# A change to a kernel

A Trainium2 kernel in raw Bass. Each change is traced through the code before it is run; then its result is given, and at the end why.

## The inputs

From the reference program:

~~~python
D_MODEL = 1024
BATCH = 1
SEQ = 512
DEPTH = 1
DEC_BATCH = 1
DEC_SEQ = 64
PAST_LEN = 1024
CHUNK = 64
D_MIX = D_MODEL
D_POOL = D_MIX // 2
POOL_WINDOWS = (2, 4, 8, 16)
N_POOL_GROUPS = len(POOL_WINDOWS)
POOL_GROUP_W = D_POOL // N_POOL_GROUPS
POOL_HIST = max(POOL_WINDOWS) - 1
D_FOX = D_MIX - D_POOL
FOX_HEADS = 8
FOX_HEAD_DIM = D_FOX // FOX_HEADS
Q_BLOCK = 128
N_MEM = 256
MEM_HEADS = 4
MEM_HEAD_DIM = D_MODEL // MEM_HEADS
D_FF = ((8 * D_MODEL // 3 + 127) // 128) * 128
CONV_W = 3
D_IN = D_POOL + 3 * D_FOX + FOX_HEADS
FORGET_BIAS = 3.0
EPS = 1e-6
kernel_name = 'hybrid_pool_fox_stream_encoder_step'
_drawn_inputs = setup_inputs
def setup_inputs(seed: int = 0) -> dict:
    key = jax.random.key(seed)
    ks = jax.random.split(key, 32)
    f32 = jnp.float32
    nrm = lambda k, shape, s: jax.random.normal(k, shape, f32) * s
    inp = {
        'x_prompt': nrm(ks[0], (BATCH, SEQ, D_MODEL), 1.0),
        'x_sample': nrm(ks[1], (DEC_BATCH, DEC_SEQ, D_MODEL), 1.0),
        'cache_fox_k': nrm(ks[2], (DEPTH, DEC_BATCH, PAST_LEN, FOX_HEADS, FOX_HEAD_DIM), 1.0),
        'cache_fox_v': nrm(ks[3], (DEPTH, DEC_BATCH, PAST_LEN, FOX_HEADS, FOX_HEAD_DIM), 1.0),
        'cache_fox_logf': jax.nn.log_sigmoid(FORGET_BIAS + nrm(ks[4], (DEPTH, DEC_BATCH, PAST_LEN, FOX_HEADS), 1.0)),
        'state_pool': nrm(ks[5], (DEPTH, DEC_BATCH, POOL_HIST, D_POOL), 1.0),
        'state_ffn_conv': nrm(ks[6], (DEPTH, DEC_BATCH, CONV_W - 1, D_FF), 1.0),
        'cache_mem_k': nrm(ks[7], (DEPTH, DEC_BATCH, N_MEM, MEM_HEADS, MEM_HEAD_DIM), 1.0),
        'cache_mem_v': nrm(ks[8], (DEPTH, DEC_BATCH, N_MEM, MEM_HEADS, MEM_HEAD_DIM), 1.0),
        'mem_prompt': nrm(ks[9], (BATCH, N_MEM, D_MODEL), 1.0),
        'g_mix': 1.0 + nrm(ks[10], (DEPTH, D_MODEL), 0.05),
        'w_in': nrm(ks[11], (DEPTH, D_MODEL, D_IN), D_MODEL ** -0.5),
        'b_f': FORGET_BIAS + nrm(ks[12], (DEPTH, FOX_HEADS), 0.5),
        'w_pool': nrm(ks[13], (DEPTH, N_POOL_GROUPS, POOL_GROUP_W, POOL_GROUP_W), POOL_GROUP_W ** -0.5),
        'pool_scale': 1.0 + nrm(ks[14], (DEPTH, D_POOL), 0.1),
        'w_o': nrm(ks[15], (DEPTH, D_MIX, D_MODEL), D_MIX ** -0.5),
        'g_xq': 1.0 + nrm(ks[16], (DEPTH, D_MODEL), 0.05),
        'g_mkv': 1.0 + nrm(ks[17], (DEPTH, D_MODEL), 0.05),
        'w_mq': nrm(ks[18], (DEPTH, D_MODEL, D_MODEL), D_MODEL ** -0.5),
        'w_mk': nrm(ks[19], (DEPTH, D_MODEL, D_MODEL), D_MODEL ** -0.5),
        'w_mv': nrm(ks[20], (DEPTH, D_MODEL, D_MODEL), D_MODEL ** -0.5),
        'w_mo': nrm(ks[21], (DEPTH, D_MODEL, D_MODEL), D_MODEL ** -0.5),
        'g_ffn': 1.0 + nrm(ks[22], (DEPTH, D_MODEL), 0.05),
        'w_up': nrm(ks[23], (DEPTH, D_MODEL, 2 * D_FF), D_MODEL ** -0.5),
        'conv_w': nrm(ks[24], (DEPTH, CONV_W, D_FF), CONV_W ** -0.5),
        'conv_b': nrm(ks[25], (DEPTH, D_FF), 0.01),
        'w_down': nrm(ks[26], (DEPTH, D_FF, D_MODEL), D_FF ** -0.5),
        'g_final': 1.0 + nrm(ks[27], (D_MODEL,), 0.05),
    }
    return inp
def setup_inputs(seed=0):
    import zlib
    import numpy as np
    out = dict(_drawn_inputs(seed))
    spreads = {}
    factors = {'cache_fox_logf': 3.535, 'g_xq': 8.0, 'conv_b': 8.0}
    for name, (base, spread) in spreads.items():
        noise = np.random.default_rng([zlib.crc32(name.encode()), seed]).standard_normal(out[name].shape)
        drawn = base * np.exp(spread * noise) if base else spread * noise
        out[name] = __import__('jax').numpy.asarray(drawn.astype(out[name].dtype))
    for name, factor in factors.items():
        out[name] = (out[name] * factor).astype(out[name].dtype)
    return out
~~~

## The kernel

This version passes the check below. Parts that the changes do not touch are left out, as marked.

~~~python
from contextlib import ExitStack
import concourse.bass as bass
from concourse import mybir
from concourse.alu_op_type import AluOpType as ALU
ACT = mybir.ActivationFunctionType
F32 = mybir.dt.float32
F32R = mybir.dt.float32r
X = mybir.AxisListType.X
P = 128
EPS = 1e-6
MASKED = -1e30
DMA_SCRATCH = 3072
class Tally:
    def __init__(self, sem):
        self.sem, self.now = sem, 0
# ... lines 16 to 18 left out
def build(nc, a, o):
    TP, D = a["x_prompt"].shape[1:]
    TS = a["x_sample"].shape[1]
    T = TP + TS
    H = T // 2
    KT = D // P
    PAST, HEADS, DH = a["cache_fox_k"].shape[2:]
    DFOX = HEADS * DH
    PAIRS = HEADS // 2
# ... lines 28 to 33 left out
    NT = TP // P
    CT = PAST // P
    KEYS = PAST + TS
# ... lines 37 to 42 left out
    W_V, W_QK, W_U, W_O, W_MK, W_MV, W_MQ, W_MO = 0, 4, 12, 16, 24, 32, 40, 48
    A_QK, A_U, A_O, A_MQ, A_MO = 0, 8, 16, 24, 32
    W_UP, W_DOWN, A_UP, A_DOWN = [], [], [], []
    w_all, a_all = 56, 40
    for _, nf in CHUNKS:
# ... lines 48 to 70 left out
    def fill_units(s):
        return range(UNIT_AT[s], UNIT_AT[s + 1]) if s < len(UNITS) else ()
# ... lines 73 to 77 left out
    decay_s_dram = nc.dram_tensor("decay_sample", (HEADS, KEYS), F32, kind="Internal").ap()
    ctx = ExitStack()
    with ctx:
# ... lines 81 to 94 left out
        w_hi = [place(f"w_hi{s}", [P, D], F32R) for s in range(2)]
        w_lo = [place(f"w_lo{s}", [P, D], F32R) for s in range(2)]
        flat_a = [place(f"a_{s}", [P, KT * T + P - TS], F32R) for s in ("hi", "lo")]
        a_hi, a_lo = (x[:, 0:KT * T].rearrange("p (k t) -> p k t", k=KT) for x in flat_a)
# ... lines 99 to 117 left out
        stat = place("stat", [P, 64])
# ... lines 119 to 132 left out
        own_both = place("own_both", [TS, HEADS, 2, DH], F32R)
# ... lines 134 to 136 left out
        k_hi = place("k_hi", [P, 2, T], F32R)
        k_lo = place("k_lo", [P, 2, T], F32R)
        k_new = place("k_new", [P, PAIRS, T])
# ... lines 140 to 161 left out
        log_s = place("log_s", [HEADS, KEYS])
        ones_row = place("ones_row", [HEADS, KEYS])
        cum_p = place("cum_p", [HEADS, TP])
        cum_s = place("cum_s", [HEADS, KEYS])
# ... lines 166 to 177 left out
        vs_sum = place("vs_sum", [TS, DFOX])
# ... lines 179 to 255 left out
        ps = [ctx.enter_context(nc.psum_tensor(f"ps{n}", [P, 2, 512], F32)) for n in range(4)]
        ACC, SC, OB = ps[0:2], ps[2], ps[3]
        TB = [ps[1][:, 0], ps[1][:, 1]]
        def sem(name):
            return ctx.enter_context(nc.semaphore(name))
        weight_landed = [sem("weight_landed0"), sem("weight_landed1")]
        weight_hi_ready, weight_lo_ready, weight_used = sem("weight_hi_ready"), sem("weight_lo_ready"), sem("weight_used")
        acc_free = sem("acc_free")
        half_done, half_hi_ready, half_free = sem("half_done"), sem("half_hi_ready"), sem("half_free")
# ... lines 265 to 279 left out
        weight_high_used = sem("weight_high_used")
        hs_hi_ready = sem("hs_hi_ready")
        vs_ready, vs_low, gate_low = sem("vs_ready"), sem("vs_low"), sem("gate_low")
        v_copied, v_free = sem("v_copied"), sem("v_free")
# ... lines 284 to 297 stand in the diff
        pv_done, o_hi_ready, o_free = sem("pv_done"), sem("o_hi_ready"), sem("o_free")
        vc_hi_ready, vc_ready = sem("vc_hi_ready"), sem("vc_ready")
        misc_landed, mem_landed = sem("misc_landed"), sem("mem_landed")
        wp_landed, wp_hi_ready, wp_ready = sem("wp_landed"), sem("wp_hi_ready"), sem("wp_ready")
# ... lines 302 to 329 left out
        def halves(acc):
            return acc[:, :, 0:H]
        def by_half(x):
            return x.rearrange("p (h t) -> p h t", h=2)
# ... lines 334 to 337 left out
        def project(slot, x_hi, x_lo, acc, feature_tiles, total, ready=None, late=1, first=0, last=None):
            last = total - 1 if last is None else last
            for k in feature_tiles:
# ... lines 341 to 343 left out
                for w, x in ((w_hi, x_hi), (w_hi, x_lo), (w_lo, x_hi)):
                    for h in range(2):
                        mm = nc.tensor.matmul(acc[:, h, 0:H], w[slot][:, c], x[:, k, h * H:h * H + H],
                                              start=(k == first and w is w_hi and x is x_hi),
                                              stop=(k == last and w is w_lo))
            if feature_tiles[-1] == last:
                mm.then_inc(weight_used, 1)
# ... lines 351 to 356 left out
        def round_weights(eng, n, slot, late=False):
            fewer = 16 * MEMORY_EARLY if late or (isinstance(n, int) and n >= W_MQ) else 0
            eng.wait_ge(weight_landed[slot], (n // 2) * 16 + 16 - fewer if isinstance(n, int) else n * 8 + (16 - 8 * slot - fewer))
            if not isinstance(n, int) or n >= 2:
                eng.wait_ge(weight_used, n - 1)
            nc.scalar.activation(w_hi[slot][:], w_raw[slot][:], ACT.Copy).then_inc(weight_hi_ready, 1)
        def rest_of_weights(eng, n, slot):
            eng.wait_ge(weight_hi_ready, n + 1)
            nc.vector.tensor_tensor(w_lo[slot][:], w_raw[slot][:], w_hi[slot][:].bitcast(F32),
                                    ALU.subtract).then_inc(weight_lo_ready, 1)
        def minus(out, x, hi):
            return nc.vector.tensor_tensor(out, x, hi, ALU.subtract)
        def scaled_minus(out, x, scale, hi):
            return nc.vector.scalar_tensor_tensor(out, x, scale, hi, ALU.mult, ALU.subtract)
        def f32(x):
            return x.bitcast(F32)
# ... lines 373 to 415 left out
        def half_task(i):
            n, half = W_QK + 2 + i // 2, i % 2
            return n, half, (n - W_QK) // 2, (n - W_QK) % 2
# ... lines 419 to 424 left out
        def hi_slots(x):
            return x[..., 1, :]
        def lo_slots(x):
            return x[..., 0, :]
        def by_head(x):
            return x.rearrange("p (h d) -> p h d", d=DH)
# ... lines 431 to 445 left out
        U_ORDER = [3, 2, 1, 0]
# ... lines 447 to 511 left out
        def _(sp):
# ... lines 513 to 526 left out
            def load(n, slot, source, shape=None):
                if not isinstance(n, int) or n >= 2:
                    sp.wait_ge(weight_lo_ready, n - 1)
# ... lines 530 to 555 left out
            for i in range(2 * KT):
                w = (a["w_mk"][0] if i < KT else a["w_mv"][0])[i % KT * P:i % KT * P + P, :]
                if i == 4:
                    sp.wait_ge(weight_used, W_O + KT)
                elif i != 5:
                    sp.wait_ge(weight_lo_ready, W_MK + i - (1 if i < 4 else 3))
                raw, landed, _ = memory_raw(i)
# ... lines 563 to 576 left out
        def _(pool):
# ... lines 578 to 584 left out
            nc.gpsimd.memset(stat[:], 1.0).then_inc(early_ready, 1)
# ... lines 586 to 606 left out
            nc.gpsimd.affine_select(out=causal[:], in_=causal[:], compare_op=ALU.is_ge, fill=MASKED, base=0,
                                    pattern=[[-1, P]], channel_multiplier=1).then_inc(masks_ready, 1)
            for t in range(16):
                nc.gpsimd.memset(early_count[:, t:t + 1], 1.0 / (t + 1))
            pool.wait_ge(cols_turned, 2)
            nc.gpsimd.memset(u_all[:, :, 0:NHIST], 0.0).then_inc(masks_ready, 1)
# ... lines 613 to 622 stand in the diff
                if j >= 1:
                    pool.wait_ge(scores_taken, ENTRIES * (j - 1) + NT * (h + 1))
                row = decay_p_dram[2 * j + h:2 * j + h + 1, :]
                pool.dma_start(decay_p[:, h, ROW:ROW + NT, :].rearrange("p c q -> p (c q)"),
                               row.partition_broadcast(P)).then_inc(decay_landed[h], 16)
            def expand_decay(j, h):
                pool.wait_ge(decay_landed[h], 16 * (j + 1))
                runs = decay_p[:, h]
                for t in (1, 2):
                    nc.gpsimd.tensor_copy(runs[:, RUN[t]:RUN[t] + t, :], runs[:, ROW:ROW + t, :])
                nc.gpsimd.tensor_tensor(runs[:, 0:ROW:NT - 1, :], runs[:, ROW:ROW + NT - 1, :],
                                        causal[:].unsqueeze(1).to_broadcast([P, NT - 1, P]), ALU.add)
                last = runs[:, ROW + NT - 1, :]
                nc.gpsimd.tensor_tensor(last, last, causal[:], ALU.add).then_inc(decay_ready[h], 1)
            def weights_low(n):
                pool.wait_ge(weight_hi_ready, n + 1)
                pool.wait_ge(weight_lo_ready, n)
# ... lines 640 to 642 left out
                ins.then_inc(weight_lo_ready, 1)
# ... lines 644 to 662 left out
            def load_sample(j):
                if j >= 1:
                    pool.wait_ge(scores_taken, ENTRIES * j)
                for h in range(2):
                    row = decay_s_dram[2 * j + h:2 * j + h + 1, :]
                    pool.dma_start(decay_s[h * DH:h * DH + DH, :], row.partition_broadcast(DH)).then_inc(decay_s_landed, 16)
# ... lines 669 to 675 left out
                if j >= 1:
                    pool.wait_ge(vc_ready, j)
                pool.dma_start(vc_raw[:], a["cache_fox_v"][0, 0, :, heads, :].rearrange("(c p) h d -> p c (h d)", p=P)).then_inc(cache_v_landed, 16)
            load_decay(0, 0)
# ... lines 680 to 688 stand in the diff
                    weights_low(W_QK + 2 * j + 3)
                    mask_sample(j)
                if j + 1 < PAIRS:
# ... lines 692 to 696 left out
                if j + 1 < PAIRS:
                    load_cache_v(j + 1)
                    weights_low(W_QK + 2 * j + 4)
                    expand_decay(j + 1, 0)
# ... lines 701 to 704 left out
            pool.wait_ge(acc_free, A_U + 1)
            window(nc.gpsimd, U_ORDER[0], after, sums_of(0)).then_inc(window_ready, 1)
            pool.wait_ge(turn_done, TURN[("P", N_ENTRIES - 4)] + 1)
            pool.wait_ge(acc_free, A_U + 2)
# ... lines 709 to 711 left out
            pool.wait_ge(weight_used, W_O)
# ... lines 713 to 721 left out
            pool.wait_ge(weight_used, W_O + KT)
# ... lines 723 to 732 left out
            pool.wait_ge(acc_free, A_UP[0])
# ... lines 734 to 738 left out
        def _(act):
# ... lines 740 to 743 left out
            def copy(out, x, scale=1.0):
                return nc.scalar.activation(out, x, ACT.Copy, scale=scale)
            act.wait_ge(early_ready, 2)
            nc.scalar.activation(stat[:, 60:61], stat[:, 61:62], ACT.Sqrt)
            def squares_of(t):
# ... lines 749 to 752 left out
                nc.scalar.activation(square[0:r, :], x_tok[0:r, t, :], ACT.Square,
                                     accum_out=stat[0:r, t:t + 1]).then_inc(x_squared, 1)
            def turned_hi(k):
                act.wait_ge(h_turned, k + 1)
                copy(a_hi[:, k, 0:TP], turn_bank(k), g_mix[:, k:k + 1]).then_inc(h_hi_ready, 1)
# ... lines 758 to 760 left out
            def normed_high(k):
                act.wait_ge(weight_used, k // 2 + 1)
                act.wait_ge(normed_made, k + 1)
                copy(a_hi[:, k, :], normed[:, k % 2, :]).then_inc(normed_hi, 1)
# ... lines 765 to 770 left out
            copy(w_hi[0][:, 0:DFOX], w_raw[0][:, 0:DFOX]).then_inc(weight_first_hi, 1)
            turned_hi(1)
            act.wait_ge(weight_landed[0], 16)
            copy(w_hi[0][:, DFOX:2 * DFOX], w_raw[0][:, DFOX:2 * DFOX]).then_inc(weight_hi_ready, 1)
# ... lines 775 to 811 left out
            for t in range(NT):
                bank, scale = ACC[t // 2][:, t % 2], stat[:, 48 + t:49 + t]
                copy(hi_slots(v_both[:, t]), by_head(bank), scale)
                copy(v_out[:, t, :], bank, scale).then_inc(v_copied, 1)
# ... lines 816 to 822 left out
            scale = stat[0:TS, 48 + NT:49 + NT]
            copy(hi_slots(own_both[:]), by_head(vs_sum[:]), scale)
            copy(v_out[0:TS, NT, :], vs_sum[:], scale).then_inc(v_copied, 1)
            def finish_q(j):
                n, b, acc = W_QK + 2 * j, j % 2, ACC[0]
                act.wait_ge(weight_used, n + 1)
                if j >= 2:
                    act.wait_ge(scores_done, ENTRIES * (j - 1))
                copy(by_half(q_hi[0:DH, b, 0:T]), halves(acc[0:DH]), QSCALE)
                for d, x in second_head(q_hi[DH:P, b], acc[DH:P]):
                    ins = copy(d, x, QSCALE)
                ins.then_inc(qk_hi_ready, 1)
# ... lines 835 to 842 stand in the diff
                    return
                b, acc = j % 2, ACC[0]
                if half == 0:
                    act.wait_ge(half_done, i // 2 + 1)
                else:
                    act.wait_ge(weight_used, n + 1)
                if keys:
                    c = slice(half * H, half * H + H)
                    copy(k_hi[:, b, c], acc[:, half, 0:H])
                    ins = copy(k_new[:, j, c], acc[:, half, 0:H])
                else:
                    if j >= 2:
                        act.wait_ge(scores_done, ENTRIES * (j - 1))
                    for d, x in query_pieces(q_hi[:, b], acc, half):
                        ins = copy(d, x, QSCALE)
                ins.then_inc(half_hi_ready, 1)
            round_weights(act, 6, 0)
            finish_q(0)
            finish_k(0)
            round_weights(act, 7, 1)
            def exponentials(s):
                j, e = divmod(s, ENTRIES)
                if e < 2 * NT:
                    act.wait_ge(scores_taken, s + 1)
                    p = prob_p[:, prompt_slot(s), 0:keys_of(e)]
                    nc.scalar.activation(p, p, ACT.Exp, bias=fox_stat[:, s, 0:1], scale=-1.0,
                                         accum_out=fox_stat[:, s, 1:2]).then_inc(exp_done, 1)
                elif e == ENTRIES - 1:
# ... lines 871 to 873 left out
            for s in range(STEPS):
# ... lines 875 to 877 left out
                if e == 6 and j < PAIRS:
# ... lines 879 to 881 left out
                    copy(hi_slots(vc_both[:]), vc_raw[:].rearrange("p c (h d) -> p (c h) d", h=2)).then_inc(vc_hi_ready, 1)
# ... lines 883 to 917 left out
            def pool_result(n):
                g = U_ORDER[n]
                act.wait_ge(pool_done, n + 1)
                copy(by_half(b_hi[:, g, :]), halves(pool_bank(n)), pool_scale[:, g:g + 1]).then_inc(pool_hi_ready, 1)
# ... lines 922 to 962 left out
            def root(n, bank):
                act.wait_ge(mean_done, n)
                nc.scalar.activation(by_half(inv_rms[:]), bank[:, :, 0:H], ACT.Sqrt, bias=eps[:]).then_inc(root_done, 1)
            residual_steps(W_O, 0, 1)
            def memory_weights(i):
                raw, landed, count = memory_raw(i)
                act.wait_ge(landed, count)
                act.wait_ge(weight_lo_ready, W_MK + i - 1)
                act.wait_ge(weight_high_used, i - 1)
                copy(w_hi[i % 2][:], raw[:]).then_inc(weight_hi_ready, 1)
# ... lines 973 to 984 left out
            act.wait_ge(weight_used, W_MK + KT)
# ... lines 986 to 998 left out
            act.wait_ge(weight_used, W_MV + KT)
            for t in range(MT):
                copy(mv_hi[:, 0, t, :].rearrange("p (b c) -> p b c", b=2), ACC[t][:], stat[:, 20 + t:21 + t]).then_inc(kv_hi, 1)
            act.wait_ge(stored, 16 * 9)
            act.wait_ge(mk_turned, 4)
            for t in range(MT):
                act.wait_ge(kv_lo, t + 1)
                kept(t, ACC[t]).then_inc(kv_out, 1)
            def queries(k):
                act.wait_ge(acc_free, A_MQ + 1 + k)
# ... lines 1009 to 1021 left out
            def turned_hi(m):
# ... lines 1023 to 1025 left out
                else:
                    copy(mpt_hi[:], ACC[1][:]).then_inc(mt_hi, 1)
# ... lines 1028 to 1082 left out
            for t in range(NT + 1):
                r = P if t < NT else TS
                act.wait_ge(y_turned, t + 1)
                nc.scalar.activation(y_junk[0:r, :].rearrange("p (b c) -> p b c", b=2), final_bank(t)[0:r], ACT.Square,
                                     accum_out=stat[0:r, 40 + t:41 + t]).then_inc(y_squared, 1)
# ... lines 1088 to 1091 left out
        def _(dve):
            link = Tally(dve_link)
            add, mult, sub = ALU.add, ALU.mult, ALU.subtract
# ... lines 1095 to 1098 left out
            def turned_lo(k):
                dve.wait_ge(h_hi_ready, k + 1)
                scaled_minus(a_lo[:, k, 0:TP], turn_bank(k), g_mix[:, k:k + 1], f32(a_hi[:, k, 0:TP])).then_inc(h_lo_ready, 1)
            def normed_value(k):
                if k >= 2:
                    dve.wait_ge(normed_ready, k - 1)
                nc.vector.scalar_tensor_tensor(normed[:, k % 2, :], x_keep[:, k, :], g_mix[:, k:k + 1], inv_rms[:], mult,
                                               mult).then_inc(normed_made, 1)
            def normed_low(k):
                dve.wait_ge(normed_hi, k + 1)
                minus(a_lo[:, k, :], normed[:, k % 2, :], f32(a_hi[:, k, :])).then_inc(normed_ready, 1)
# ... lines 1110 to 1114 left out
            minus(w_lo[0][:, 0:DFOX], w_raw[0][:, 0:DFOX], f32(w_hi[0][:, 0:DFOX])).then_inc(weight_first_lo, 1)
            turned_lo(1)
            dve.wait_ge(hs_turned, 1)
            nc.vector.tensor_tensor(x_gained_s[:], SC[:, 0].rearrange("p (k t) -> p k t", k=KT),
                                    g_mix.unsqueeze(2).to_broadcast([P, KT, TS]), mult).then_inc(hs_gained, 1)
            dve.wait_ge(weight_hi_ready, 1)
            minus(w_lo[0][:, DFOX:2 * DFOX], w_raw[0][:, DFOX:2 * DFOX], f32(w_hi[0][:, DFOX:2 * DFOX])).then_inc(weight_lo_ready, 1)
# ... lines 1122 to 1138 left out
            nc.vector.reciprocal(stat[:, 48:48 + NT + 1], stat[:, 8:8 + NT + 1]).then_inc(x_scale, 1)
# ... lines 1140 to 1174 left out
            dve.wait_ge(weight_used, 4)
            nc.vector.tensor_copy(vs_sum[:], SC[TS:P, 0]).then_inc(vs_low, 1)
            dve.wait_ge(vs_low, 1)
            nc.vector.tensor_tensor(vs_sum[:], vs_sum[:], SC[0:TS, 0], add).then_inc(vs_ready, 1)
            def value_low(t):
                dve.wait_ge(v_copied, t + 1)
                scaled_minus(lo_slots(v_both[:, t]), by_head(ACC[t // 2][:, t % 2]), stat[:, 48 + t:49 + t],
                             f32(hi_slots(v_both[:, t]))).then_inc(v_free, 1)
# ... lines 1183 to 1185 left out
            nc.vector.tensor_copy(by_half(z[:]), OB[GATE_LO:GATE_LO + HEADS, :, 0:H]).then_inc(gate_low, 1)
            dve.wait_ge(gate_low, 1)
            nc.vector.scalar_tensor_tensor(by_half(z[:]), OB[0:HEADS, :, 0:H], b_f[:], by_half(z[:]), add,
# ... lines 1189 to 1191 left out
            rest_of_weights(dve, 5, 1)
            value_low(2)
            value_low(3)
            after(nc.vector.memset(ones_row[:], 1.0))
            dve.wait_ge(gate_act, 1)
            after(minus(logf[:], z_min[:], z_abs[:]))
            dve.wait_ge(gate_done, 2)
            nc.vector.tensor_copy(log_s[:, 0:PAST].rearrange("h (b t) -> h b t", b=2), SC[0:HEADS]).then_inc(gate_dve, 1)
# ... lines 1200 to 1209 stand in the diff
                scaled_minus(by_half(q_lo[0:DH, b, 0:T]), halves(acc[0:DH]), QSCALE, by_half(f32(q_hi[0:DH, b, 0:T])))
                for (d, x), (hi, _) in zip(second_head(q_lo[DH:P, b], acc[DH:P]), second_head(q_hi[DH:P, b], acc[DH:P])):
                    ins = scaled_minus(d, x, QSCALE, f32(hi))
                ins.then_inc(acc_free, 1)
            def finish_k(j):
                b, acc = j % 2, ACC[j == 0]
                dve.wait_ge(qk_hi_ready, 2 * j + 2)
                minus(by_half(k_lo[:, b, :]), halves(acc), by_half(f32(k_hi[:, b, :]))).then_inc(acc_free, 1)
            def finish_half(i):
                n, half, j, keys = half_task(i)
                b, acc = j % 2, ACC[0]
                if n >= W_U:
                    g = U_ORDER[n - W_U]
                    if half == 0:
                        dve.wait_ge(half_done, i // 2 + 1)
                        ins = nc.vector.tensor_copy(u_all[:, g, NHIST:NHIST + H], acc[:, 0, 0:H])
                    else:
                        dve.wait_ge(weight_used, n + 1)
                        nc.vector.tensor_copy(u_all[:, g, NHIST + H:NHIST + TP], acc[:, 1, 0:TP - H])
                        ins = nc.vector.tensor_copy(u_all[:, g, U_S:U_S + TS], acc[:, 1, TP - H:H])
                else:
                    dve.wait_ge(half_hi_ready, i + 1)
                    if keys:
                        c = slice(half * H, half * H + H)
                        ins = minus(k_lo[:, b, c], acc[:, half, 0:H], f32(k_hi[:, b, c]))
                    else:
                        for (d, x), (hi, _) in zip(query_pieces(q_lo[:, b], acc, half), query_pieces(q_hi[:, b], acc, half)):
                            ins = scaled_minus(d, x, QSCALE, f32(hi))
                ins.then_inc(acc_free if half else half_free, 1)
            def finish_u(n, slot):
                g, acc = U_ORDER[n], ACC[slot]
                dve.wait_ge(weight_used, W_U + n + 1)
# ... lines 1242 to 1251 stand in the diff
                    finish_half(i)
                if s < N_ENTRIES:
                    dve.wait_ge(scores_done, s + 1)
# ... lines 1255 to 1261 left out
                    elif e in (0, NT):
# ... lines 1263 to 1302 left out
                if out is not None:
# ... lines 1304 to 1315 left out
                    if m < OUTPUTS - 1:
                        dst = o_sum[j_o % 2][m // 2 * DH:m // 2 * DH + DH, m % 2 * wide:m % 2 * wide + wide]
                        ins = nc.vector.tensor_tensor(dst.rearrange("p (g q) -> p g q", q=q), x, bank[0:DH, :, 1], mult)
                    else:
                        for h in range(2):
                            ins = nc.vector.tensor_tensor(o_sum[j_o % 2][h * DH:h * DH + DH, TP:T], x[:, h], bank[0:DH, h, 1], mult)
                    ins.then_inc(o_free, 1)
                if pair_after(s) == PAIRS - 1:
# ... lines 1324 to 1329 stand in the diff
                    rest_of_weights(dve, n, n % 2)
            def mix(n):
                g = U_ORDER[n]
# ... lines 1333 to 1340 left out
                nc.vector.scalar_tensor_tensor(d[:, w - 1:TP], total[:, NHIST + w - 1:NHIST + TP], 1.0 / w,
                                               u[:, NHIST + w - 1:NHIST + TP], mult, sub)
# ... lines 1343 to 1346 left out
                nc.vector.tensor_tensor(d[:, 0:w - 1], d[:, 0:w - 1], u[:, c], sub).then_inc(diff_ready, 1)
# ... lines 1348 to 1350 left out
            def pool_result(n):
                g = U_ORDER[n]
                dve.wait_ge(pool_hi_ready, n + 1)
                scaled_minus(by_half(b_lo[:, g, :]), halves(pool_bank(n)), pool_scale[:, g:g + 1],
                             by_half(f32(b_hi[:, g, :]))).then_inc(acc_free, 1)
# ... lines 1356 to 1364 left out
            dve.wait_ge(acc_free, A_U + 4)
# ... lines 1366 to 1384 left out
            def residual_steps(w0, first, gain, lo, hi):
                nc.vector.memset(square_sum[:], 0.0).then_inc(sum_ready, 1)
                with dve.Fori(0, KT // 2) as i:
                    for c in range(2):
                        k = i * 2 + c
                        rest_of_weights(dve, k + (w0 + 2), c)
                        dve.wait_ge(weight_used, k + (w0 + 1))
                        x = flat(x_t, k)
                        nc.vector.tensor_tensor(by_half(x), by_half(x), halves(ACC[c]), add).then_inc(acc_free, 1)
                        dve.wait_ge(acc_free, k + ((A_O if first == 0 else A_MO) + 1))
                        nc.vector.tensor_tensor(gained[:], x, gain[:, bass.ds(k, 1)].to_broadcast([P, T]),
                                                mult).then_inc(gained_ready, 1)
# ... lines 1397 to 1406 left out
            def memory_weights(i):
                dve.wait_ge(weight_hi_ready, W_MK + i + 1)
                dve.wait_ge(weight_used, W_MK + i - 1)
                minus(w_lo[i % 2][:], memory_raw(i)[0][:], f32(w_hi[i % 2][:])).then_inc(weight_lo_ready, 1)
# ... lines 1411 to 1413 left out
            nc.vector.reciprocal(stat[:, 20:22], stat[:, 18:20]).then_inc(mem_stat_dve, 1)
# ... lines 1415 to 1434 left out
            def queries(k):
                dve.wait_ge(weight_used, W_MQ + 1 + k)
                dve.wait_ge(mq_ready, k)
                nc.vector.tensor_tensor(by_half(gained[:]), halves((SC, OB)[k % 2]), by_half(inv_rms[:]), mult).then_inc(acc_free, 1)
# ... lines 1439 to 1441 left out
                scaled_minus(b_lo[:, k, :], gained[:], MSCALE, f32(b_hi[:, k, :])).then_inc(mq_ready, 1)
                rest_of_weights(dve, W_MQ + 2 + k, k % 2)
            def maxima(s):
# ... lines 1445 to 1447 left out
                nc.vector.tensor_scalar(mem_stat[0:r, n, 4:8], mem_stat[0:r, n, 0:4], -1.0, None, mult).then_inc(ms_max, 1)
# ... lines 1449 to 1456 left out
            def turned_lo(m):
# ... lines 1458 to 1461 left out
                else:
                    minus(mpt_lo[:], ACC[1][:], f32(mpt_hi[:])).then_inc(mt_ready, 1)
# ... lines 1464 to 1509 left out
            for k, (f0, nf) in enumerate(CHUNKS):
                with dve.Fori(0, nf) as i:
# ... lines 1512 to 1514 left out
                    dve.wait_ge(weight_used, i * 2 + (W_UP[k] + 1))
                    acc = ACC[0]
                    nc.vector.tensor_tensor(gate[:, 2:2 + H], acc[:, 0, 0:H], inv_rms[:, 0:H], mult)
                    nc.vector.tensor_tensor(gate[:, 2 + H:2 + TP], acc[:, 1, 0:TP - H], inv_rms[:, H:TP], mult)
                    nc.vector.tensor_tensor(gate[:, GAP + 2:TE], acc[:, 1, TP - H:H], inv_rms[:, TP:T], mult).then_inc(acc_free, 1)
# ... lines 1520 to 1522 left out
                    dve.wait_ge(acc_free, i * 2 + (A_UP[k] + 1))
# ... lines 1524 to 1527 left out
                    nc.vector.scalar_tensor_tensor(conv_b[:, 2:TE], gate[:, 1:TE - 1], par[:, 1:2], conv_a[:, 2:TE],
                                                   mult, add).then_inc(conv_second, 1)
                    dve.wait_ge(conv_second, i + (f0 + 1))
                    nc.vector.scalar_tensor_tensor(conv_a[:, 2:TE], gate[:, 0:TE - 2], par[:, 0:1], conv_b[:, 2:TE],
                                                   mult, add).then_inc(conv_ready, 1)
                    dve.wait_ge(weight_used, i * 2 + (W_UP[k] + 2))
                    nc.vector.tensor_tensor(by_half(up_b[:]), halves(ACC[1]), by_half(inv_rms[:]), mult).then_inc(acc_free, 1)
                    dve.wait_ge(acc_free, i * 2 + (A_UP[k] + 2))
                    dve.wait_ge(silu_ready, f + 1)
                    nc.vector.tensor_tensor(hidden[:, 0:TP], silu[:, 0:TP], up_b[:, 0:TP], mult)
                    nc.vector.tensor_tensor(hidden[:, TP:T], silu[:, GAP:GAP + TS], up_b[:, TP:T], mult).then_inc(hidden_ready, 1)
# ... lines 1539 to 1541 left out
                def down(k_, n, c):
                    dve.wait_ge(weight_used, n + 1)
                    x = flat(x_t, k_)
                    nc.vector.tensor_tensor(by_half(x), by_half(x), halves(ACC[c]), add).then_inc(acc_free, 1)
# ... lines 1546 to 1554 left out
            for t in range(NT + 1):
# ... lines 1556 to 1558 left out
                nc.vector.scalar_tensor_tensor(y_tok[0:r, t, :].rearrange("p (b c) -> p b c", b=2), final_bank(t)[0:r],
                                               stat[0:r, 56 + t:57 + t], g_final[0:r, :].rearrange("p (b c) -> p b c", b=2),
                                               mult, mult).then_inc(y_ready, 1)
        @block.tensor
        def _(pe):
            mm, turn = nc.tensor.matmul, nc.tensor.transpose
# ... lines 1565 to 1579 left out
            def values(k):
                n, sub = W_V + k // 2, k % 2
                if k == 0:
                    pe.wait_ge(weight_first_lo, 1)
                else:
                    pe.wait_ge(weight_lo_ready, n + 1)
# ... lines 1586 to 1597 left out
                if sub == 1:
                    ins.then_inc(weight_used, 1)
# ... lines 1600 to 1634 left out
            for k in range(KT):
                pe.wait_ge(normed_ready, k + 1)
                for w, x in ((wf_both, a_hi), (wf_hi, a_lo)):
                    for h in range(2):
                        ins = mm(OB[:, h, 0:H], w[:, k, :], x[:, k, h * H:h * H + H],
                                 start=(k == 0 and x is a_hi), stop=(k == KT - 1 and x is a_lo))
            ins.then_inc(gate_done, 1)
            pe.wait_ge(weight_lo_ready, W_QK + 1)
            pe.wait_ge(v_free, 2)
            project(0, a_hi, a_lo, ACC[0], range(KT), KT)
            pe.wait_ge(vs_ready, 1)
            for c in range(CT):
                ins = turn(SC[0:HEADS, c // 4, c % 4 * P:c % 4 * P + P], cl_tok[:, c, :], ident[:])
            ins.then_inc(gate_done, 1)
# ... lines 1649 to 1656 stand in the diff
                        pe.wait_ge(scores_taken, s - 1)
                    else:
                        pe.wait_ge(gate_dve, 3)
                    if e == 0:
                        pe.wait_ge(acc_free, A_QK + 2 * j + 2)
                    bank, w = SC[:, s % 2], keys_of(e)
                    if e < 2 * NT:
                        c = Q_AT[e // NT] + e % NT * P
                        c = slice(c, c + P)
                        for q, kk in ((q_hi, k_hi), (q_hi, k_lo), (q_lo, k_hi)):
                            ins = mm(bank[:, 0:w], q[:, b, c], kk[:, b, 0:w], start=(q is q_hi and kk is k_hi), stop=(q is q_lo))
                    elif e < ENTRIES - 1:
                        c = slice((e - 2 * NT) * 512, (e - 2 * NT) * 512 + 512)
                        pe.wait_ge(turn_ready, TURN[("K", j, 1)] + 1)
                        for q, kk in ((q_hi, kc_hi), (q_hi, kc_lo), (q_lo, kc_hi)):
                            ins = mm(bank, q[:, b, TP:TP + P], kk[:, c], start=(q is q_hi and kk is kc_hi), stop=(q is q_lo))
                    else:
                        for q, kk in ((q_hi, k_hi), (q_hi, k_lo), (q_lo, k_hi)):
                            ins = mm(bank[:, 0:TS], q[:, b, TP:TP + P], kk[:, b, TP:T], start=(q is q_hi and kk is k_hi), stop=(q is q_lo))
                    ins.then_inc(scores_done, 1)
                for t in turns_of(s):
# ... lines 1678 to 1683 stand in the diff
                            ins = turn(TB[t % 2][:, c * P:c * P + P], kc_raw[:, what[2] * 4 + c, :], ident[:])
                    else:
                        e_t = what[1] % ENTRIES
# ... lines 1687 to 1692 left out
                            n_t = 4 if e_t < ENTRIES - 1 else 0
                        for c in range(n_t):
                            ins = turn(TB[t % 2][:, c * P:c * P + P], p[:, c * P:c * P + P], ident[:])
# ... lines 1696 to 1718 stand in the diff
                        pe.wait_ge(acc_free, A_U + 2)
                    project(0, a_hi, a_lo, ACC[0], LAST_FILL[e], KT)
                for g in values_of(s):
# ... lines 1722 to 1725 left out
                    if eg in (0, 2, 4, 6, 8) and output_bank_free(n) is not None:
# ... lines 1727 to 1742 left out
                    if ends_output(g):
                        pe.wait_ge(inverse_ready, n + 1)
                        _, q = output_parts(n)
# ... lines 1746 to 1753 left out
            pe.wait_ge(weight_lo_ready, W_U + 4)
            pe.wait_ge(turn_ready, len(TURNS))
            project(1, a_hi, a_lo, ACC[1], range(KT), KT)
            def pool_map(n):
                g, bank = U_ORDER[n], pool_bank(n)
                pe.wait_ge(diff_lo_ready, n + 1)
                pe.wait_ge(acc_free, A_U + 4 + max(n - 1, 0))
# ... lines 1761 to 1798 left out
            pe.wait_ge(weight_lo_ready, W_O + 1)
            pe.wait_ge(acc_free, A_U + 3)
# ... lines 1801 to 1811 left out
            def project_all(w0, a0, x_hi, x_lo, total=KT, rounds=KT // 2, ready=None, late=1, second=None):
                with pe.Fori(0, rounds) as i:
                    for c in range(2):
                        pe.wait_ge(weight_lo_ready, i * 2 + (w0 + c + 1))
                        pe.wait_ge(acc_free, i * 2 + (a0 + c - 1))
# ... lines 1817 to 1819 left out
            pe.wait_ge(acc_free, A_O)
            parts = [(0, k) for k in range(GROUPS)] + [(1, k) for k in (*range(GROUPS, KT), *range(GROUPS))]
            for i, (c, k) in enumerate(parts):
                if (c, k) == (1, GROUPS):
                    pe.wait_ge(weight_lo_ready, W_O + 2)
# ... lines 1825 to 1828 left out
            def memory_tile(n, slot, banks, k):
# ... lines 1830 to 1836 left out
                pe.wait_ge(weight_lo_ready, n + 1)
# ... lines 1838 to 1841 left out
                ins.then_inc(weight_used, 1)
# ... lines 1843 to 1845 left out
            pe.wait_ge(acc_free, A_O + KT)
# ... lines 1847 to 1862 left out
            def queries(k):
                pe.wait_ge(weight_lo_ready, W_MQ + k + 1)
                if k < 2:
                    pe.wait_ge(mk_ready, 2 * k + 2)
                else:
                    pe.wait_ge(acc_free, A_MQ + k - 1)
                project(k % 2, a_hi, a_lo, (SC, OB)[k % 2], range(KT), KT)
            def scores(s):
# ... lines 1871 to 1873 left out
                elif s == SAMPLE:
                    pe.wait_ge(mk_ready, 8)
                    pe.wait_ge(acc_free, A_MQ + KT)
# ... lines 1877 to 1900 left out
            def memory_values(m):
# ... lines 1902 to 1904 left out
                elif m == 2:
                    pe.wait_ge(acc_free, A_MQ + KT)
# ... lines 1907 to 1956 left out
            pe.wait_ge(weight_lo_ready, W_MO + 1)
# ... lines 1958 to 1965 left out
            pe.wait_ge(weight_lo_ready, W_MO + 2)
# ... lines 1967 to 1970 left out
            output_part(0, range(KT), 1).then_inc(weight_used, 1)
            output_part(1, range(6, KT), 0)
            output_part(1, range(KT), 1).then_inc(weight_used, 1)
            project_all(W_MO + 2, A_MO + 2, b_hi, b_lo, rounds=KT // 2 - 1)
            for c in range(2):
                pe.wait_ge(weight_lo_ready, W_UP[0] + c + 1)
# ... lines 1977 to 2003 left out
def declare(nc, shapes):
    a = {n: nc.dram_tensor(f"in_{n}", shapes[n], F32, kind="ExternalInput").ap() for n in _INS}
    depth, batch, _, heads, dh = shapes['cache_fox_k']
    _, tp, d = shapes['x_prompt']
# ... lines 2008 to 2029 left out
~~~

## The check

Each version is built for the chip and then run in the instruction-level simulator with its race detector on. The run must end, and the outputs must be finite and agree with the reference within bounds. A version can fail by a data race, a semaphore race, a deadlock, NaN or inf, wrong values, a read of memory that it has not written, or a refusal by the build. The simulator fills memory that was never written with NaN and refuses most reads of bytes that still belong to an earlier tile. The race detector takes semaphore waits and drains, with what follows from them, as order. Queue order serves between TensorE's matmuls and transposes, except in the row-tile case below; on another engine it does not order a compute instruction's write after an earlier compute instruction's read, whatever the distance. It also counts as data races, when nothing orders them, two engines on one PSUM bank and 32-partition quadrant, reads included; two matmuls from different row tiles of one tiling mode into one bank and quadrant; and two Pool instructions in which different Q7 cores both read or both write the same 16 partitions, the cores being counted from each operand's start partition. A wait on an engine's compute instruction covers its earlier compute instructions. Most reads of SBUF or PSUM bytes last written under another tensor's name are refused, padding included.

## Change 1, to the kernel above

~~~diff
--- before.py
+++ after.py
@@ -284,14 +284,14 @@
         window_ready, hs_lo_ready = sem("window_ready"), sem("hs_lo_ready")
         wf_hi_ready, wf_ready = sem("wf_hi_ready"), sem("wf_ready")
         gate_done, gate_act, gate_dve = sem("gate_done"), sem("gate_act"), sem("gate_dve")
-        cum_ready, cum_stored = sem("cum_ready"), sem("cum_stored")
+        cum_ready, cum_stored, cum_stored_s = sem("cum_ready"), sem("cum_stored"), sem("cum_stored_s")
         decay_landed = [sem("decay_landed0"), sem("decay_landed1")]
         decay_s_landed = sem("decay_s_landed")
         decay_ready, decay_s_ready = [sem("decay_ready0"), sem("decay_ready1")], sem("decay_s_ready")
         o_aux_ready, o_part = sem("o_aux_ready"), sem("o_part")
         o_low_ready, o_low_last = sem("o_low_ready"), sem("o_low_last")
         cache_k_landed, cache_v_landed = sem("cache_k_landed"), sem("cache_v_landed")
-        qk_hi_ready = sem("qk_hi_ready")
+        qk_hi_ready, first_keys_copied = sem("qk_hi_ready"), sem("first_keys_copied")
         scores_done, scores_taken = sem("scores_done"), sem("scores_taken")
         exp_done, inverse_ready = sem("exp_done"), sem("inverse_ready")
         turn_done, turn_hi_ready, turn_ready = sem("turn_done"), sem("turn_hi_ready"), sem("turn_ready")
@@ -613,10 +613,9 @@
             pool.wait_ge(v_copied, NT + 1)
             pool.dma_start(o["fox_v_prompt"][0, 0].rearrange("(t p) h d -> p t (h d)", p=P), v_out[:, 0:NT, :]).then_inc(stored, 16)
             pool.dma_start(o["fox_v_sample"][0, 0].rearrange("t h d -> t (h d)"), v_out[0:TS, NT, :]).then_inc(stored, 16)
-            pool.wait_ge(cum_ready, 2)
+            pool.wait_ge(cum_ready, 1)
             pool.dma_start(decay_p_dram, cum_p[:]).then_inc(cum_stored, 16)
-            pool.dma_start(decay_s_dram, cum_s[:]).then_inc(cum_stored, 16)
-            pool.wait_ge(cum_stored, 32)
+            pool.wait_ge(cum_stored, 16)
             pool.wait_ge(stored, 32)
             pool.wait_ge(x_saved, 16)
             def load_decay(j, h):
@@ -680,9 +679,12 @@
             load_decay(0, 1)
             load_cache_k(0)
             load_cache_v(0)
+            pool.wait_ge(cum_ready, 2)
+            pool.dma_start(decay_s_dram, cum_s[:]).then_inc(cum_stored_s, 16)
             pool.wait_ge(v_free, NT + 1)
+            expand_decay(0, 1)
+            pool.wait_ge(cum_stored_s, 16)
             load_sample(0)
-            expand_decay(0, 1)
             mask_sample(0)
             for j in range(PAIRS):
                 if j >= 1:
@@ -835,8 +837,8 @@
             def finish_k(j):
                 n, b, acc = W_QK + 2 * j + 1, j % 2, ACC[j == 0]
                 act.wait_ge(weight_used, n + 1)
-                copy(by_half(k_hi[:, b, :]), halves(acc))
-                copy(by_half(k_new[:, j, :]), halves(acc)).then_inc(qk_hi_ready, 1)
+                copy(by_half(k_hi[:, b, :]), halves(acc)).then_inc(qk_hi_ready, 1)
+                copy(by_half(k_new[:, j, :]), halves(acc)).then_inc(first_keys_copied, 1)
             def finish_half(i):
                 n, half, j, keys = half_task(i)
                 if n >= W_U:
@@ -1200,10 +1202,6 @@
             nc.vector.tensor_copy(log_s[:, PAST:KEYS], logf[:, TP:T]).then_inc(gate_dve, 1)
             dve.wait_ge(gate_dve, 3)
             nc.vector.tensor_tensor_scan(cum_p[:], ones_row[:, 0:TP], logf[:, 0:TP], 0.0, mult, sub).then_inc(cum_ready, 1)
-            nc.vector.tensor_tensor_scan(cum_s[:], ones_row[:], log_s[:], 0.0, mult, sub).then_inc(cum_ready, 1)
-            dve.wait_ge(v_copied, NT + 1)
-            scaled_minus(lo_slots(own_both[:]), by_head(vs_sum[:]), stat[0:TS, 48 + NT:49 + NT],
-                         f32(hi_slots(own_both[:]))).then_inc(v_free, 1)
             def finish_q(j):
                 b, acc = j % 2, ACC[0]
                 dve.wait_ge(qk_hi_ready, 2 * j + 1)
@@ -1242,10 +1240,13 @@
                 nc.vector.tensor_copy(u_all[:, g, NHIST:NHIST + H], acc[:, 0, 0:H])
                 nc.vector.tensor_copy(u_all[:, g, NHIST + H:NHIST + TP], acc[:, 1, 0:TP - H])
                 nc.vector.tensor_copy(u_all[:, g, U_S:U_S + TS], acc[:, 1, TP - H:H]).then_inc(acc_free, 1)
+            finish_q(0)
             rest_of_weights(dve, 6, 0)
-            finish_q(0)
+            dve.wait_ge(v_copied, NT + 1)
+            scaled_minus(lo_slots(own_both[:]), by_head(vs_sum[:]), stat[0:TS, 48 + NT:49 + NT],
+                         f32(hi_slots(own_both[:]))).then_inc(v_free, 1)
             finish_k(0)
-            rest_of_weights(dve, 7, 1)
+            nc.vector.tensor_tensor_scan(cum_s[:], ones_row[:], log_s[:], 0.0, mult, sub).then_inc(cum_ready, 1)
             for s in range(STEPS):
                 j, e = divmod(s, ENTRIES)
                 for i in halves_after(s):
@@ -1324,6 +1325,8 @@
                     dve.wait_ge(o_hi_ready, PAIRS)
                     minus(b_lo[:, GROUPS + PAIRS - 1, :], o_sum[(PAIRS - 1) % 2][:],
                           f32(b_hi[:, GROUPS + PAIRS - 1, :])).then_inc(o_low_last, 1)
+                if s == 1:
+                    rest_of_weights(dve, 7, 1)
                 n = weights_after(s)
                 if n is not None and n >= W_U + 2:
                     dve.wait_ge(weight_lo_ready, n)
@@ -1649,8 +1652,28 @@
             pe.wait_ge(weight_lo_ready, W_QK + 2)
             pe.wait_ge(v_free, 4)
             project(1, a_hi, a_lo, ACC[1], range(KT), KT)
+            def fill(s):
+                for u in fill_units(s):
+                    n, half, _, _ = half_task(u // KT)
+                    k = u % KT
+                    if k == 0:
+                        if half == 0:
+                            pe.wait_ge(weight_lo_ready, n + 1)
+                        if n == W_QK + 2:
+                            pe.wait_ge(acc_free, A_QK + 1)
+                        elif half == 0:
+                            pe.wait_ge(half_free, n - W_QK - 2)
+                        else:
+                            pe.wait_ge(acc_free, A_QK + n - W_QK)
+                    for w, x in ((w_hi, a_hi), (w_hi, a_lo), (w_lo, a_hi)):
+                        ins = mm(ACC[0][:, half, 0:H], w[n % 2][:, k * P:k * P + P], x[:, k, half * H:half * H + H],
+                                 start=(k == 0 and w is w_hi and x is a_hi), stop=(k == KT - 1 and w is w_lo))
+                    if k == KT - 1:
+                        ins.then_inc(weight_used if half else half_done, 1)
             for s in range(STEPS):
                 j, e = divmod(s, ENTRIES)
+                if s == 0:
+                    fill(0)
                 if s < N_ENTRIES:
                     b = j % 2
                     if s >= 2:
@@ -1678,6 +1701,8 @@
                     what = TURNS[t]
                     if t >= 2:
                         pe.wait_ge(turn_ready, t - 1)
+                    else:
+                        pe.wait_ge(first_keys_copied, 1)
                     if what[0] == "K":
                         pe.wait_ge(cache_k_landed, 16 * (what[1] + 1))
                         for c in range(4):
@@ -1696,23 +1721,8 @@
                         if n_t == 0:
                             ins = turn(TB[t % 2][0:TS, 0:P], p[:, 0:TS], ident[:])
                     ins.then_inc(turn_done, 1)
-                for u in fill_units(s):
-                    n, half, _, _ = half_task(u // KT)
-                    k = u % KT
-                    if k == 0:
-                        if half == 0:
-                            pe.wait_ge(weight_lo_ready, n + 1)
-                        if n == W_QK + 2:
-                            pe.wait_ge(acc_free, A_QK + 2)
-                        elif half == 0:
-                            pe.wait_ge(half_free, n - W_QK - 2)
-                        else:
-                            pe.wait_ge(acc_free, A_QK + n - W_QK)
-                    for w, x in ((w_hi, a_hi), (w_hi, a_lo), (w_lo, a_hi)):
-                        ins = mm(ACC[0][:, half, 0:H], w[n % 2][:, k * P:k * P + P], x[:, k, half * H:half * H + H],
-                                 start=(k == 0 and w is w_hi and x is a_hi), stop=(k == KT - 1 and w is w_lo))
-                    if k == KT - 1:
-                        ins.then_inc(weight_used if half else half_done, 1)
+                if s > 0:
+                    fill(s)
                 if j == PAIRS and e in LAST_FILL:
                     if e == 0:
                         pe.wait_ge(weight_lo_ready, W_U + 3)
~~~

### Trace

1. Hunks in order.
   - Semaphores: `cum_stored_s` and `first_keys_copied` are added.
   - Pool, before the decay loads: the wait drops to `cum_ready` 1, only `cum_p` is stored, and `cum_stored` is awaited at 16.
   - Pool, after `load_cache_v(0)`: it waits for `cum_ready` 2, stores `cum_s` on `cum_stored_s`, runs `expand_decay(0, 1)`, waits for 16, then runs `load_sample(0)`.
   - ScalarE `finish_k`: `qk_hi_ready` moves to the `k_hi` copy, and the `k_new` copy raises `first_keys_copied`.
   - VectorE: the `cum_s` scan and the `own_both` low part leave their old place.
   - VectorE: the order becomes `finish_q(0)`, `rest_of_weights(dve, 6, 0)`, `own_both`, `finish_k(0)`, `cum_s` scan.
   - VectorE: `rest_of_weights(dve, 7, 1)` moves to the end of s == 1.
   - TensorE: the fill loop becomes `fill(s)`. It comes before the scores at s = 0, its first wait is `A_QK + 1`, and the first turns wait for `first_keys_copied`.

2. `cum_ready` and the stores. The `cum_p` scan brings `cum_ready` to 1 and the `cum_s` scan brings it to 2, both on VectorE. Pool waits for 1 before `pool.dma_start(decay_p_dram, cum_p[:])` and for 2 before `pool.dma_start(decay_s_dram, cum_s[:])`. Could `load_decay(0, 0)` read `decay_p_dram` early? `pool.wait_ge(cum_stored, 16)` closes that: one DMA is on that semaphore, and a full 16 means its data has landed. `load_sample(0)` reads `decay_s_dram` after `cum_stored_s` 16, the full count of its only DMA. Whether a left-out line waits for `cum_stored` at 32 cannot be seen.

3. Does the later `cum_s` scan make a cycle? Pool at `cum_ready` 2 needs VectorE past `finish_k(0)`. That needs `qk_hi_ready` 2 from ScalarE, which needs `weight_used` 6. TensorE's second `project` brings that count after `weight_lo_ready` 6 and `v_free` 4. Weight 5's low part is `rest_of_weights(dve, 5, 1)`, earlier on VectorE, and `v_free` 4 is raised by `value_low(3)`. No printed link returns to the waiting Pool. The `place` lines are left out, so nothing can be said about overlays between `decay_p` and the scan's operands.

4. `v_free`. `value_low` for t = 0..3 gives 1 to 4, and `own_both` gives 5 = NT + 1. Pool's wait for 5 precedes both `expand_decay(0, 1)` and `load_sample(0)`. ScalarE's `v_copied` reaches 5 before its `round_weights(act, 6, 0)`, so VectorE's wait for NT + 1 after weight 6 is met. The count holds.

5. The fill at s = 0. The first unit is n = 6, half 0, k = 0. It waits for `weight_lo_ready` 7 and `acc_free` ≥ 1, and writes `ACC[0][:, 0]`. Is `acc_free` 1 raised by the reader of `ACC[0]`? With j = 0, VectorE `finish_q` takes `acc = ACC[0]`, waits for `qk_hi_ready` 1 (ScalarE's last `q_hi` copy), and ends `ins.then_inc(acc_free, 1)`. Both readers are therefore done. `finish_k(0)` uses `ACC[1]`, so it need not be awaited here. If the fill reaches half 1 of n = 6, the same branch applies and the same bank pair is free. The first scores still wait for `A_QK + 2`.

6. Weight 6 low: `weight_hi_ready` 7 comes from a copy that waited for `weight_used` 5, when `project(0, ...)` had finished with slot 0. Weight 7 low now follows scores 0 and 1. For n = 7, slot 1, TensorE waits for `weight_lo_ready` 8. At s = 1 TensorE issues scores 1 (`scores_done` 2) and its turns before `fill(1)`, so VectorE can pass `dve.wait_ge(scores_done, 2)` even if that fill stopped for weight 7. `UNIT_AT` is left out, but one weight is 2 halves × 8 = 16 units. A fill at s = 0 that reached unit 16 would stop TensorE before scores 0; whether it does is not printed. Pool's `weights_low(8)` waits for `weight_lo_ready` 8, after weight 7, so the order of that count holds.

7. The split in `finish_k`. Before, ScalarE ran two copies from `halves(acc)` and raised `qk_hi_ready` only after the second. Now it is:
   `copy(by_half(k_hi[:, b, :]), halves(acc)).then_inc(qk_hi_ready, 1)`
   `copy(by_half(k_new[:, j, :]), halves(acc)).then_inc(first_keys_copied, 1)`
   With j = 0, `acc = ACC[j == 0]` is `ACC[1]`, that is `ps[1]`: two banks, 128 partitions, with columns 0 to 287 of each read (T = 576, H = 288).
   `finish_q` brought `qk_hi_ready` to 1, so the first copy here brings it to 2.

8. What does VectorE do at 2? Its `finish_k(0)` runs `dve.wait_ge(qk_hi_ready, 2 * j + 2)`, a wait for 2, and then `minus(by_half(k_lo[:, b, :]), halves(acc), by_half(f32(k_hi[:, b, :]))).then_inc(acc_free, 1)`. Its `acc` is also `ACC[1]`. The read of `k_hi` is covered. Is the PSUM read ordered against the `k_new` copy? The wait covers ScalarE only up to the `k_hi` copy; the `k_new` copy is the next instruction on that queue. `first_keys_copied` is the only increment that reports it, and its printed wait is TensorE's before the first turns. VectorE's waits ahead of `finish_k(0)` (`v_copied` 5, `weight_hi_ready` 7) belong to earlier ScalarE work.

9. Does anything make ScalarE's `k_new` copy wait for VectorE's `minus`, ordering the pair the other way? The two copies are adjacent with no wait between them. ScalarE is free to start the second just when VectorE is released. Both instructions read the same two banks in all four quadrants. The Trainium skill's page "PSUM — Partial Sum Buffer" states that a ScalarE read and a VectorE read of one bank and quadrant at once raise `PSUM_COLLISION` and mostly return wrong data, and the check counts read against read. The pair is unordered, a bank conflict.

10. Remaining places. TensorE's first turn writes `TB`, which is `ps[1]`, after `acc_free` 2 (scores 0) and `first_keys_copied` 1, so both readers of `ACC[1]` are done there; later turns follow in TensorE order. `k_new` keeps its own ScalarE copy. `first_keys_copied` has one increment, since `finish_k(0)` is ScalarE's only printed call. The later `finish_half` path raises `half_hi_ready` after both key copies, so it lacks this fault.

11. Weighing. Operands and shapes are unchanged, so no refusal by the build is visible. The printed lines show no certain cycle; the unseen `UNIT_AT` and placement remain small risks. The fault met first is in `finish_k(0)`: VectorE's `minus` and ScalarE's `k_new` copy both read the banks of `ps[1]` with no order between them, on every schedule, because no semaphore links them. The forecast is a data race reported as a PSUM bank conflict.

Verdict before the run: it fails with a data race (chance of passing: 4 in 100).

### Result

The version failed with a data race.

~~~text
PsumBankConflict: PSUM bank conflict (core 0): DVE READ(ps1) and the earlier Activation READ(ps1) both use PSUM bank 2, partitions 0-31, and nothing orders them: the earlier instruction is Activation instruction #61 and engine DVE is only synchronized with Activation instructions through #60.
Prior Instruction I-879 : ACT Activation out=[dt.float32@k_new_87_set:[[2304, 128], [1, 576]]] in=[dt.float32@ps1_set:[[1024, 128], [512, 2], [1, 288]], 0, 1, 0] func=ActivationFunctionType.Copy  update:S[first_keys_copied]++1
Current Instruction I-1999 : DVE TensorTensor wait:S[qk_hi_ready]>=2 out=[dt.float32r@k_lo_86_set:[[1152, 128], [1, 576]]] in=[dt.float32@ps1_set:[[1024, 128], [512, 2], [1, 288]], dt.float32@k_hi_85_set:[[1152, 128], [1, 576]]] op=AluOpType.subtract  update:S[acc_free]++1
~~~

## Trying a fix

Steps 8 and 9 found this. Prior I-879, Activation #61, is the `k_new` copy; current I-1999 is VectorE's `minus`; #60, the `k_hi` copy, raises the awaited `qk_hi_ready` 2. Repair: the `k_new` copy waits for that `minus`, so low keys still need only `k_hi`.

~~~diff
--- before.py
+++ after.py
@@ -839,4 +839,5 @@
                 act.wait_ge(weight_used, n + 1)
                 copy(by_half(k_hi[:, b, :]), halves(acc)).then_inc(qk_hi_ready, 1)
+                act.wait_ge(acc_free, A_QK + 2 * j + 2)
                 copy(by_half(k_new[:, j, :]), halves(acc)).then_inc(first_keys_copied, 1)
             def finish_half(i):
~~~

With j = 0, `acc_free` 2 follows VectorE's `minus`, so the two reads of `ps1` are ordered. That `minus` needs ScalarE only through the `k_hi` copy, so no printed cycle arises. The first turns still wait for `first_keys_copied`, hence for both readers. What remains is unseen: how far `fill(0)` runs, overlays met by the later `cum_s` scan, and left-out waits on `cum_stored` or `qk_hi_ready`. Passing is more likely than not. Chance of passing: 80 in 100.

The patched version failed with a data race.

~~~text
RaceCondition: Single-core race (core 0)
WRITE(vc_both_91) without proper synchronization with prior op READ(cum_s_106) that updates cum_stored_s to 16, but this WRITE only waited on cum_stored_s >= 0. The prior op is SDMA packets on SWDGE queue 0 (qPoolDynamic) engines 0,1,2,3,4,5,6,7 (#14 on engine 0).
Prior Instruction I-557 :  PL DMACopy wait:S[cum_ready]>=2 out=[dt.float32@decay_sample_set:[[1088, 8], [1, 1088]]] in=[dt.float32@cum_s_106_set:[[1088, 8], [1, 1088]]] queue=qPoolDynamic mode=Copy oob_is_err=True cce_op=AluOpType.bypass single_packet=False ant_dge_precooked=False  update:S[cum_stored_s]+=16
Current Instruction I-915 : ACT Activation wait:S[cache_v_landed]>=16 out=[dt.float32r@vc_both_91_set+64:[[2048, 128], [128, 16], [1, 64]]] in=[dt.float32@vc_raw_77_set:[[1024, 128], [1, 1024]], 0, 1, 0] func=ActivationFunctionType.Copy  update:S[vc_hi_ready]++1
~~~

### A second try, on top of the first

The first fault is gone; another that it hid now shows. The prior line, I-557, is Pool's `cum_s` store, which raises `cum_stored_s` by 16. The current line, I-915, is ScalarE's first `vc_both` copy, with `cache_v_landed` 16 and no wait on that store: `cum_stored_s >= 0`. The two tensors share bytes. Formerly Pool awaited both stores (`cum_stored` 32) before `load_cache_v(0)`, so its landing also reported the `cum_s` read. The change issued `decay_s_dram`'s store after `load_cache_v(0)`, so that order is lost; Pool's own wait comes later. The copy needs the store's full 16. Waiting there leaves the early cache load in place, and Pool's part likely follows `vc_hi_ready`; the full count also implies the scan ended.

~~~diff
--- before.py
+++ after.py
@@ -883,4 +883,5 @@
                     if j >= 1:
                         act.wait_ge(pv_done, ENTRIES * j)
+                    act.wait_ge(cum_stored_s, 16)
                     copy(hi_slots(vc_both[:]), vc_raw[:].rearrange("p c (h d) -> p (c h) d", h=2)).then_inc(vc_hi_ready, 1)
                 for t in turns_of(s):
~~~

The only DMA on `cum_stored_s` brings it to 16, so the wait orders the copy after the whole read of `cum_s`, and through `cum_ready` 2 after the scan. For later pairs it already holds. The store needs VectorE's scan, which needs ScalarE only through the earlier `k_hi` copy, so no printed cycle arises. Another unseen overlay with `cum_s`, `log_s` or `ones_row`, written by another engine, remains the main risk. Chance of passing: 77 in 100.

The patched version passed the check.

The pass confirms both waits in the simulator; the patched version was not run on a chip. Each wait gives a real order, so the faults are cured. Given up: the `k_new` copy, and weight 7's rounding behind it on ScalarE, wait for `minus`; the first `vc_both` copy waits for the store. "Pool's part likely follows" guesses at left-out lines. The second wait was never run alone.

## Why change 1 failed

The check counts two engines in one PSUM bank and quadrant as a data race where nothing orders them, reads included. Before the change the increment stood on the `k_new` copy, so a wait for 2 covered both copies.

The Trainium skill's PSUM page measured error 1004 and mostly wrong data for colliding ScalarE and VectorE reads, so on a chip the result could be wrong whenever the two overlap. This kernel was not run there.

The second fault falls under another rule of the check: an order between a DMA and a compute engine's instruction must follow from a semaphore wait or a drain. Where two names share bytes, a DMA's read of the old tensor must have been reported complete, directly or through other waits, before another engine writes the new one. Before the change, the cache landing reported the `cum_s` read, since Pool had waited for that store before it issued the load.

The trace in hindsight. Steps 7 to 9 decided the first fault, and the first failing run confirms them. The second was not found: step 3 weighed overlays only between `decay_p` and the scan's operands, and step 2 followed the `cum_s` store only to the reader of `decay_s_dram`, not to a later writer over `cum_s` itself. Step 11's "placement" was listed among the "small risks", yet it held a real race.

Step 1 is false in "its first wait is `A_QK + 1`": for the first unit `pe.wait_ge(weight_lo_ready, n + 1)` comes first, at 7 with n = 6, as step 5 says. It did not affect the finding. Step 8's "the only increment that reports it" is too strong: a wait on an engine's compute instruction covers its earlier compute instructions, so `weight_hi_ready` 8, raised by the next printed ScalarE instruction, reports the copy too. VectorE's printed wait for that count is at s == 1, after `minus`, so the finding stands.

The numbers in steps 7 and 8 recount correctly: T = 576, H = 288, `qk_hi_ready` 2.

Steps 2, 3 and 6 left doubts on unseen lines: other `cum_stored` waits, overlays, and `UNIT_AT`. The second run turned up one overlay. The pass settles the rest in the simulator for the patched version only, since its added waits may also order other accesses in the left-out lines.

To carry over. When a semaphore increment moves from the last to an earlier of two instructions that access one PSUM bank, check every other engine released by that count for an access to the same bank and quadrant; reading against reading is already a conflict where nothing orders the two. When a DMA or the wait on it moves behind another issue, also check which later instructions relied on the old order: writers over the DMA's source bytes, and readers or writers of its destination bytes.
